# A change to a kernel

A Trainium2 kernel in Tile. Each change is traced through the code before it is run; then its result is given, and at the end why.

## The inputs

From the reference program:

~~~python
D_MODEL = 1024
BATCH = 1
SEQ = 1024
DEPTH = 2
HEAD_DIM = 64
NSA_HEADS = 8
NSA_GROUPS = 2
NSA_HPG = NSA_HEADS // NSA_GROUPS
CMP_BLOCK = 32
CMP_STRIDE = 16
CMP_HIDDEN = 256
SEL_BLOCK = 64
N_SEL = 8
WINDOW = 512
FORCE_BONUS = 1e4
DSA_HEADS = 8
IDX_HEADS = 4
IDX_DIM = 64
DSA_TOPK_MAX = 256
Q_BLOCK = 128
N_BUCKETS = 32
T5_MAX_DIST = 128
N_ATTN_HEADS = NSA_HEADS + DSA_HEADS
LRU_WIDTH = 512
LRU_BLOCKS = 8
LRU_BLOCK_DIM = LRU_WIDTH // LRU_BLOCKS
CONV_WIDTH = 4
LRU_C = 8.0
MLSTM_HEADS = 4
MLSTM_DIM = 128
MLSTM_WIDTH = MLSTM_HEADS * MLSTM_DIM
MLSTM_CHUNK = 64
PLE_DIM = 256
RMS_EPS = 1e-6
NEG = -1e30
N_EVEN = (DEPTH + 1) // 2
N_ODD = DEPTH // 2
NSA_WIDTH = NSA_HEADS * HEAD_DIM
DSA_WIDTH = DSA_HEADS * HEAD_DIM
NSA_KV = NSA_GROUPS * HEAD_DIM
ATTN_SPLITS = (NSA_WIDTH, 6 * NSA_KV, 3 * NSA_HEADS, NSA_WIDTH,
               DSA_WIDTH, HEAD_DIM, HEAD_DIM, IDX_HEADS * IDX_DIM, IDX_DIM, IDX_HEADS, DSA_WIDTH)
ATTN_IN = sum(ATTN_SPLITS)
~~~

The reference program's inputs, by name, type and shape:

~~~text
x: float32 [1, 1024, 1024]
p: float32 [2, 1, 1024, 256]
norm_g: float32 [2, 1024]
final_g: float32 [1024]
ple_w: float32 [2, 256, 1024]
ple_gate_w: float32 [2, 1024, 1024]
t5_table: float32 [32, 16]
attn_w_in: float32 [1, 1024, 3292]
attn_w_out: float32 [1, 1024, 1024]
cmp_pos_k: float32 [1, 32, 64]
cmp_w1_k: float32 [1, 2048, 256]
cmp_w2_k: float32 [1, 256, 64]
cmp_pos_v: float32 [1, 32, 64]
cmp_w1_v: float32 [1, 2048, 256]
cmp_w2_v: float32 [1, 256, 64]
rec_w_in: float32 [1, 1024, 3592]
rec_w_out: float32 [1, 1024, 1024]
lru_conv_w: float32 [1, 4, 512]
lru_conv_b: float32 [1, 512]
lru_wa: float32 [1, 8, 64, 64]
lru_ba: float32 [1, 512]
lru_wx: float32 [1, 8, 64, 64]
lru_bx: float32 [1, 512]
lru_lambda: float32 [1, 512]
mlstm_conv_w: float32 [1, 4, 1024]
mlstm_conv_b: float32 [1, 1024]
mlstm_b_i: float32 [1, 4]
mlstm_b_f: float32 [1, 4]
~~~

## The kernel

This version passes the check below. Parts that the changes do not touch are left out, as marked.

~~~python
import math
from contextlib import ExitStack
import numpy as np
import concourse.bass as bass
import concourse.tile as tile
from concourse import mybir
from concourse._compat import with_exitstack
F32 = mybir.dt.float32
F32R = mybir.dt.float32r
BF = mybir.dt.bfloat16
I32 = mybir.dt.int32
AF = mybir.ActivationFunctionType
OP = mybir.AluOpType
AX = mybir.AxisListType
S = 1024
D = 1024
KT = 8
NT = 8
BIG = 1e30
INF = 3e38
AHEAD, MID = 6, 2
STEPS = (2, 3)
BURST = 2000
WARM = 14
LOAD, PREP, POST = 1, 5, 10
LB = 5
GAP = 6
FIRST = 5
FILL = (0,) * 8 + (2, 2, 2, 2, 1)
LATE = ()
PT = 6
LATER = ((0, 30), (80, 30))
DELAY = (7, 4)
HOLD = {1: 4, 2: 5}
PRI = 0
TINY = 1.1754943508222875e-38
EPS = 1e-6
C_ID, C_W, C_CM, C_FORCE, C_ANY, C_TRI, C_LAST, C_MLC, C_END = 0, 128, 512, 640, 768, 769, 897, 1025, 1153
def rd(ap):
    return ap.bitcast(F32)
class Pinned:
    def __init__(self, tc, eng):
        self.tc, self.eng = tc, eng
    def __getattr__(self, name):
        def call(*args, **kw):
            return self.tc.keep_in_program_order(getattr(self.eng, name)(*args, **kw))
        return call
@with_exitstack
def trunk_kernel(ctx: ExitStack, tc: tile.TileContext, a, out):
    nc = tc.nc
    T, V, A, G = nc.tensor, nc.vector, nc.scalar, nc.gpsimd
    const = ctx.enter_context(tc.tile_pool(name="const", bufs=1))
    wq = nc.gpsimd
    h1 = ctx.enter_context(tc.tile_pool(name="h1", bufs=8))
    dram = ctx.enter_context(tc.tile_pool(name="dram", bufs=1, space=bass.MemoryType.DRAM))
    def wide(pool, shape, dt=F32, name="wide"):
        return pool.tile(list(shape), dt, name=name, tag="wide")
    def tmp(dt=F32, name="tmp", shape=(128, 512)):
        return tmpp.tile(list(shape), dt, name=name, tag="tmp")
    def mm2(name="mm2"):
        return psum.tile([128, 1024], F32, name=name, tag="mm", bufs=2)
    def mm1(name="mm1"):
        return psum.tile([128, 512], F32, name=name, tag="m1", bufs=3)
    def mmn(name):
        return psum.tile([128, 512], F32, name=name, tag="n1", bufs=1)
    scopes = {}
    def enter(name, **kw):
        scopes[name] = ExitStack()
        return scopes[name].enter_context(tc.tile_pool(name=name, reuse_waits="tile", **kw))
    def leave(*names):
        for n in names:
            scopes.pop(n).close()
    l0 = enter("l0", bufs=1)
    psum = enter("ps0", bufs=1, space=bass.MemoryType.PSUM)
    xp = enter("xp", bufs=1)
    rel = enter("rel", bufs=4)
    bigp = enter("big", bufs=7)
    wts, stage = enter("wts", bufs=3), 3
    small = enter("small", bufs=1)
    tmpp = enter("tmp0", bufs=5)
    def big(dt=F32, name="big", shape=(128, 1024)):
        return bigp.tile(list(shape), dt, name=name, tag="big")
    def key(dt=F32R, name="key"):
        return l0.tile([128, 1024], dt, name=name, tag="key", bufs=5)
    cst = const.tile([128, 128], F32, name="cst")
    cst0 = l0.tile([128, C_TRI - C_W], F32, name="cst0")
    ident = cst[:, C_ID:C_ID + 128]
    gn = const.tile([128, 3, KT], F32, name="gn")
    ones = const.tile([128, 1], F32, name="ones")
    V.memset(ones, 1.0)
    zero = const.tile([128, 1], F32, name="zero")
    V.memset(zero, 0.0)
    junkc = const.tile([128, 1], F32, name="junkc")
    lo, hi = slice(0, 64), slice(64, 128)
    def split(h, l, src, eng=V):
        A.activation(h, src, AF.Copy)
        eng.tensor_tensor(l, src, rd(h), op=OP.subtract)
    HALF = (slice(0, 512), slice(512, 1024))
    def square_sum(x, acc):
        sq = tmp(name="sq")[:, :x.shape[1]]
        A.activation(sq, x, AF.Square)
        if acc is None:
            return sq
        V.tensor_tensor(sq, acc, sq, OP.add)
        return sq
    def rstd(parts, table):
        ps = mmn("ps_ss")
        T = Pinned(tc, nc.tensor)
        n = parts[0].shape[1] // 128
        for t in range(n):
            for j, acc in enumerate(parts):
                T.matmul(ps[:, t:t + 1], acc[:, t * 128:(t + 1) * 128], ones, start=j == 0, stop=j == len(parts) - 1)
        v = small.tile([128, 3, n], F32, name="rs", bufs=2)
        V.tensor_scalar(v[:, 0], ps[:, :n], 1.0 / D, EPS, op0=OP.mult, op1=OP.add)
        if table:
# ... lines 116 to 121 left out
        for _ in range(1 if table else 3):
# ... lines 123 to 126 left out
    def along(v):
        r = mmn("ps_rs")
        for t in range(v.shape[1]):
            T.matmul(r[:, t * 128:(t + 1) * 128], v[:, t:t + 1].to_broadcast([128, 128]), ident, start=True, stop=True)
        return r
    def halves(pool, name):
        w = [wide(pool, (128, 2, 2, 512), F32R, name) for _ in range(KT // 2)]
        return [(w[k // 2][:, k % 2, 0], w[k // 2][:, k % 2, 1]) for k in range(KT)]
    def scaled(x, g, k, h, l):
        A.activation(h, x, AF.Copy, scale=gn[:, g, k:k + 1])
        V.scalar_tensor_tensor(l, x, gn[:, g, k:k + 1], rd(h), op0=OP.mult, op1=OP.subtract)
    def norms(acc, cols, rows, i, table=False, later=0):
        c = rstd(acc, table)
        V.tensor_copy(cols[:, i * 4:i * 4 + 4], c)
        with tc.high_priority(offset=-later):
            A.activation(rows[:, HALF[i]], along(c), AF.Copy)
    def weights(src, shape, dst=None, space=None):
        a, b = shape
        wh, wl = dst or (wts.tile([128, 1024], F32R, name="wh", tag="wh"),
                         wts.tile([128, 1024], F32R, name="wl", tag="wl"))
        step = max(1, 512 // b)
        for i in range(0, a, step):
            m = min(step, a - i) * b
            w = space or wts.tile([128, 512], F32, name="w", tag="w", bufs=stage)
            wq.dma_start(w[:, :m].rearrange("p (a b) -> p a b", b=b), src[:, i:min(a, i + step)])
            split(wh[:, i * b:i * b + m], wl[:, i * b:i * b + m], w[:, :m], G)
        return [(wh[:, i * b:i * b + b], wl[:, i * b:i * b + b]) for i in range(a)]
    def mm3(ps, wh, wl, xh, xl, first, last):
        T.matmul(ps, wh, xh, start=first, stop=False)
        T.matmul(ps, wh, xl, start=False, stop=False)
        T.matmul(ps, wl, xh, start=False, stop=last)
    def proj(src, X, nk=KT, w=None):
        w = w or weights(src, (nk, 128))
        ps = mm2("ps_proj")
        for c, sl in enumerate(HALF):
            for k in range(nk):
                mm3(ps[:, sl], *w[k], *X[c][k], k == 0, k == nk - 1)
        return ps
    def tokens(X, t, k):
        sl = slice(t % 4 * 128, t % 4 * 128 + 128)
        h, l = X[t // 4][k]
        return h[:, sl], l[:, sl]
    def pair(dt=F32R, n=("kh", "kl")):
        return big(dt, n[0]), big(dt, n[1])
    def times_norm(ps, scale=1.0):
        for sl in HALF:
            t = tmp(name="pn")
            V.scalar_tensor_tensor(t, ps[:, sl], scale, nrow[:, sl], op0=OP.mult, op1=OP.mult)
            yield sl, t
    def stack_q(ps, dst):
        for sl, t in times_norm(ps):
            for e in range(2):
                own, oth = slice(e * 64, e * 64 + 64), slice(64 - e * 64, 128 - e * 64)
                A.activation(dst[e][own, sl], t[own], AF.Copy)
                V.tensor_tensor(dst[e][oth, sl], t[own], rd(dst[e][own, sl]), OP.subtract)
    def stack_k(t, own, kh, kl):
        oth = slice(64 - own.start, 128 - own.start)
        A.activation(kh[own], t[own], AF.Copy)
        A.activation(kh[oth], t[own], AF.Copy)
        V.tensor_tensor(kl[own], t[own], rd(kh[own]), OP.subtract)
        V.tensor_tensor(kl[oth], t[own], rd(kh[own]), OP.subtract)
    def stack_hl(t, own, k, A=A, V=V):
        oth = slice(64 - own.start, 128 - own.start)
        A.activation(k[own], t[own], AF.Copy)
        V.tensor_tensor(k[oth], t[own], rd(k[own]), OP.subtract)
    nc.sync.dma_start(gn, a["gn"])
    nc.gpsimd.dma_start(cst, a["cst"][:, :C_W])
    wbx = xp.tile([128, 4224], F32R, name="wbx", tag="x")
    wb = []
    ncol = const.tile([128, NT], F32, name="ncol")
    nrow = const.tile([128, S], F32, name="nrow")
    A.activation(ncol[:, :1], zero, AF.Sqrt)
    X = [halves(h1, "x0") for _ in range(2)]
    xin, win = [], []
    def load_x(i, k):
        x = key(F32, "x") if len(xin) < 5 else big(name="x")
        xin.append(x.rearrange("p (a b) -> p a b", a=2))
        for j in range(0, 2, 1 if len(xin) == 1 else 2):
            m = 1 if len(xin) == 1 else 2
            nc.sync.dma_start(xin[-1][:, j:j + m], a["x"][k + j:k + j + m, :, HALF[i]].rearrange("k p s -> p k s"))
    def load_wb(w, n):
        w = w[:, :n * 348].rearrange("p (a b) -> p a b", a=n)
        nc.scalar.dma_start(w, a["wb"][:, len(win):len(win) + n, :])
        win.extend(w[:, j] for j in range(n))
    load_x(0, 0)
    for j in range(2):
        load_wb(wts.tile([128, 512], F32, name="w", tag="w", bufs=stage), 1)
    load_x(0, 2)
    load_wb(small.tile([128, 1024], F32, name="wb", tag="bt"), 2)
    load_x(0, 4)
    load_wb(big(name="wb"), 2)
    load_x(0, 6)
    load_wb(big(name="wb"), 2)
    for k in range(0, KT, 2):
        load_x(1, k)
    idle = rel.tile([128, 512], BF, name="idle", tag="relu")
    V.memset(idle, 0.0)
    ps = mmn("ps_idle")
    for _ in range(WARM):
        T.matmul(ps, idle[:, :128], idle, start=True, stop=True)
    PV, PA, PG = Pinned(tc, V), Pinned(tc, A), Pinned(tc, G)
    part = lambda i, k: xin[4 * i + k // 2][:, k % 2]
    def scale_tile(i, k):
        h, l = X[i][k]
        PA.activation(h, part(i, k), AF.Copy, scale=gn[:, 0, k:k + 1])
        PV.scalar_tensor_tensor(l, part(i, k), gn[:, 0, k:k + 1], rd(h), op0=OP.mult, op1=OP.subtract)
    def square(i, k, acc):
        sq = tmp(name="sq")
        PA.activation(sq, part(i, k), AF.Square)
        if acc is not None:
            PV.tensor_tensor(sq, acc, sq, OP.add)
        return sq
    for k in range(KT):
        b = wbx[:, k * 696:k * 696 + 696] if k < 6 else big(F32R, "wb")
        wb.append((b[:, :348], b[:, 348:696]))
        PA.activation(wb[k][0], win[k], AF.Copy)
        PG.tensor_tensor(wb[k][1], win[k], rd(wb[k][0]), op=OP.subtract)
        scale_tile(0, k)
    acc = None
    for k in range(KT):
        acc = square(0, k, acc)
        scale_tile(1, k)
    norms([acc], ncol, nrow, 0, True)
    acc = None
    for k in range(KT):
        acc = square(1, k, acc)
    norms([acc], ncol, nrow, 1, True)
    def fetched(c):
        wh, wl = (wts.tile([128, 1024], F32R, name=n, tag=n) for n in ("wh", "wl"))
        parts = []
        for i in range(2):
            sl = slice(i * 512, i * 512 + 512)
            w = wts.tile([128, 512], F32, name="w", tag="w", bufs=stage)
            PG.dma_start(w.rearrange("p (a b) -> p a b", b=128), a["wa"][c][:, i * 4:i * 4 + 4])
            def part(w=w, sl=sl):
                PA.activation(wh[:, sl], w, AF.Copy)
                PG.tensor_tensor(wl[:, sl], w, rd(wh[:, sl]), op=OP.subtract)
            parts.append(part)
        return [(wh[:, k * 128:k * 128 + 128], wl[:, k * 128:k * 128 + 128]) for k in range(KT)], parts
    def prefetch(c):
        w, parts = fetched(c)
        for f in parts:
            f()
        return w
    PG.dma_start(cst0, a["cst"][:, C_W:C_TRI])
    wi3 = [prefetch(c) for c in range(3)]
    tok = l0.tile([128, NT, 348], F32, name="tok")
    gate, wi = tok[:, :, 320:344], tok[:, :, 344:]
    banks = [m[:, sl] for m in (mm2("ps_tok"), mm2("ps_tok")) for sl in HALF] + [mm1("ps_tok") for _ in range(3)]
    for t in range(NT):
        ps = banks[t] if t < 7 else mm2("ps_tok")
        for k in range(KT):
            mm3(ps[:, :348], *tokens(X, t, k), *wb[k], k == 0, k == KT - 1)
        A.activation(tok[:, t], ps[:, :348], AF.Copy, scale=ncol[:, t:t + 1])
    A.activation(gate, gate, AF.Sigmoid)
    A.activation(junkc, gate[:, NT - 1, :1], AF.Exp)
    V.tensor_scalar(wi, wi, 0.0625, None, op0=OP.mult)
    sm = small.tile([128, 288], F32, name="sm")
    nc.sync.dma_start(sm, a["sm"])
    pos, w2 = sm[:, :32].rearrange("p (a b) -> p a b", a=2), sm[:, 32:288].rearrange("p (a b c) -> p a b c", a=2, b=2)
    t5 = tmp(name="t5", shape=(96, 32))
    nc.sync.dma_start(t5, a["t5"])
    tb = small.tile([96, 16], F32, name="tb")
    tbb = small.tile([97, 16], BF, name="tbb")
    tbp = small.tile([96, 16], BF, name="tbp")
    ohb = small.tile([97, 2, 383], BF, name="ohb", tag="bt")
    nc.gpsimd.dma_start(ohb, a["oh"])
    V.memset(tbb[96:97], BIG)
    V.tensor_tensor(tb, t5[:, 16:], t5[:, :16], OP.subtract)
    for c in range(3):
        V.tensor_copy(tbp, tb)
        V.tensor_copy(tbb[c * 32:c * 32 + 32], tbp[c * 32:c * 32 + 32])
        V.tensor_tensor(tb, tb, tbp, OP.subtract)
    bd = dram.tile([16, 128, 385], F32, name="bd")
    bd1 = dram.tile([16, 384], F32, name="bd1")
    ps = mm1("ps_b")
    T.matmul(ps[:16, :383], tbb, ohb[:, 1], start=True, stop=True)
    brow = tmp(name="brow", shape=(16, 384))
    A.activation(brow[:, :383], ps[:16, :383], AF.Copy)
    nc.sync.dma_start(bd1[:, :383], brow[:, :383])
    for g in range(0, 16, 4):
        nc.scalar.dma_start(bd[g:g + 4, :, :383].rearrange("h p c -> p h c"),
                          bd1[g:g + 4, :383].unsqueeze(0).to_broadcast([128, 4, 383]))
    biasc = l0.tile([128, 8, 120], F32, name="biasc")
    G.memset(biasc[:, :, :48], 0.0)
    G.memset(biasc[:, :, 63:], BIG)
    ps = mm1("ps_bc")
    for i in range(15):
        c = i - 8
        T.matmul(ps[:, i * 16:(i + 1) * 16], ohb[:, 0, 96 - 16 * c:224 - 16 * c], tbb, start=True, stop=True)
    for j, h in enumerate((0, 2, 1, 3)):
        A.activation(biasc[:, j:8:4, 48:63], ps[:, :240].rearrange("p (j h) -> p h j", h=16)[:, h:8:4], AF.Copy)
    chunks = list(range(7, 23)) + [3, 4, 6, 5]
    got = []
    qi = []
    for c in range(2):
        q2 = pair(n=("qi", "qi"))
        stack_q(proj(None, X, w=wi3[c]), q2)
        qi += q2
        got.append(fetched(chunks[c]))
        for f in got[c][1]:
            f()
    ps = proj(None, X, w=wi3[2])
    ki, kb = pair(), key()
    for sl, t in times_norm(ps):
        stack_k(t, lo, ki[0][:, sl], ki[1][:, sl])
        stack_hl(t, hi, kb[:, sl])
    ps_first = mm2("ps_proj")
    def first_projection():
        for c, sl in enumerate(HALF):
            for k in range(KT):
                mm3(ps_first[:, sl], *got[0][0][k], *X[c][k], k == 0, k == KT - 1)
                yield
    T = Pinned(tc, nc.tensor)
    between = first_projection()
    for _ in range(3):
        next(between)
    xall = xp.tile([128, 4224], F32, name="xall", tag="x")
    mall = l0.tile([128, 4224], BF, name="mall")
    xs, ms = {}, {}
    POOL = ()
    for t in range(2, NT):
        n = 128 * (t + 1)
        xs[t] = xall[:, 64 * t * (t + 1) - 384:64 * t * (t + 1) - 384 + n]
        ms[t] = mall[:, 64 * t * (t + 1) - 384:64 * t * (t + 1) - 384 + n]
        for h in range(4):
            for c in range(0, n, 512):
                m = min(512, n - c)
                ps = mm1("ps_idx")
                for i in range(2):
                    T.matmul(ps[:, :m], qi[h][:, t * 128:(t + 1) * 128], ki[i][:, c:c + m], start=i == 0, stop=i == 1)
                x = xs[t][:, c:c + m]
                e = V
                r = rel.tile([128, 512], F32, name="relu", tag="relu")
                PA.activation(r[:, :m], ps[:, :m], AF.Relu)
                if h == 0:
                    e.tensor_scalar(x, r[:, :m], wi[:, t, 0:1], None, op0=OP.mult)
                else:
                    e.scalar_tensor_tensor(x, r[:, :m], wi[:, t, h:h + 1], x, op0=OP.mult, op1=OP.add)
            next(between, None)
        if t == 3:
            got.append(fetched(chunks[2]))
# ... lines 369 to 371 left out
    T = nc.tensor
    qd = dram.tile([4, NT, 64, 2, 4, 128], F32, name="qd")
    zd = dram.tile([8, 128, S], F32, name="zd")
    ks, kw = [key(), key()], [key(), key()]
    def keys_of_groups(t, dst, sl):
        stack_hl(t, lo, dst[0][:, sl])
        stack_hl(t, hi, dst[1][:, sl])
    w1 = [[], []]
    def load_w1(w, tiles):
        for v in tiles:
            m = v.shape[1] // 256
            v = v.rearrange("p (a b) -> p a b", b=256)
            nc.sync.dma_start(v, a["w1"][w][:, len(w1[w]):len(w1[w]) + m, :])
            w1[w] += [v[:, i] for i in range(m)]
    def small_tiles():
        return [rel.tile([128, 512], F32, name="w1", tag="relu") for _ in range(4)]
    def weight_tiles():
        return [rd(wts.tile([128, 1024], F32R, name="w1", tag=n)[:]) for n in ("wh", "wl")]
    load_w1(0, small_tiles())
    ACT_T = (2, 5, 7)
    thr = const.tile([128, 6], F32, name="thr")
    for t in range(2, NT):
        V.memset(thr[:, t - 2:t - 1], 128 * (t + 1) - (511.5 if t in ACT_T else 255.5))
    cnt = const.tile([128, 6], F32, name="cnt")
    pre = const.tile([128, 6], I32, name="pre")
    cand = const.tile([128, 6], I32, name="cand")
    ncand = const.tile([128, 6], F32, name="ncand")
    keep = const.tile([128, 6], I32, name="keep")
    kth = const.tile([128, 6], F32, name="kth")
    junk = xp.tile([128, 1024], BF, name="junk")
    junka = xp.tile([128, 1024], mybir.dt.int8, name="junka")
    equal = const.tile([128, 1], F32, name="equal")
    PA.activation(equal, zero, AF.Sign)
    V.tensor_scalar(equal, equal, -1.0, 1.0, op0=OP.mult, op1=OP.add)
    bigc = const.tile([128, 1], F32, name="bigc")
    V.memset(bigc, BIG)
    def count(x, thresh, op, dst):
        PV.tensor_scalar(junk[:, :x.shape[1]], x, thresh, None, op0=op, op1=OP.add, accum_out=dst)
    def search_step(bit, fill):
        PV.tensor_scalar(cand, pre, 1 << bit, None, op0=OP.bitwise_xor)
        for t in range(2, NT):
            j = slice(t - 2, t - 1)
# ... lines 414 to 418 left out
        for f in fill:
            f()
        PV.tensor_tensor(keep, cnt, thr, OP.is_le)
        PV.copy_predicated(pre, keep, cand)
    def search_end():
        PV.tensor_scalar(ncand, pre.bitcast(F32), -1.0, None, op0=OP.mult)
        PV.tensor_tensor(kth, pre.bitcast(F32), ncand, OP.max)
        PV.tensor_scalar(kth, kth, TINY, None, op0=OP.is_ge)
        PV.tensor_tensor(kth, kth, pre.bitcast(F32), OP.mult)
    def choose(t):
        j = slice(t - 2, t - 1)
        n = 128 * (t + 1)
        w = big(name="tk")
        if t in ACT_T:
            k = kth[:, j]
            PV.tensor_scalar(w[:, :n], xs[t], k, INF, op0=OP.is_lt, op1=OP.mult)
            PV.tensor_tensor_reduce(w[:, :n], w[:, :n], xs[t], 1.0, INF, OP.add, OP.min, k)
        else:
            k = pre[:, j].bitcast(F32)
        PA.activation(junka[:, :n], xs[t], AF.Sign, bias=k, scale=-1.0, accum_out=cnt[:, j])
        PV.tensor_scalar(junk[:, :n], xs[t], k, None, op0=OP.is_equal)
        rank = w
        PV.tensor_tensor_scan(rank[:, :n], junk[:, :n], zero.to_broadcast([128, n]), 0.0, op0=OP.add, op1=OP.max)
        PV.scalar_tensor_tensor(cnt[:, j], rank[:, n - 1:n], equal, cnt[:, j], op0=OP.mult, op1=OP.add)
        PV.tensor_scalar(cnt[:, j], cnt[:, j], 0.5, 256.0 - n / 2, op0=OP.mult, op1=OP.add)
        PV.scalar_tensor_tensor(rank[:, :n], rank[:, :n], cnt[:, j], junk[:, :n], op0=OP.is_le, op1=OP.mult)
        PV.scalar_tensor_tensor(xs[t], xs[t], k, rank[:, :n], op0=OP.is_gt, op1=OP.add)
        A.activation(ms[t], xs[t], AF.Identity, bias=bigc, scale=-BIG)
    def store_q(c, q2, t0, n):
        for i in range(2):
            for e in range(2):
                nc.sync.dma_start(qd[c // 2, t0:t0 + n, :, i, (c % 2) * 2 + e, :].rearrange("t d q -> d t q"),
                                  rd(q2[i][e * 64:e * 64 + 64, :n * 128]).rearrange("d (t q) -> d t q", t=n))
    def half_proj(ps, w, i, out):
        for k in range(KT):
            mm3(ps, *w[k], *X[i][k], k == 0, k == KT - 1)
        V.tensor_tensor(out, ps, nrow[:, HALF[i]], OP.mult)
    def q_done(c, t):
        q2 = pair(n=("qst", "qst"))
        PA.activation(q2[0], t, AF.Copy)
        G.tensor_tensor(q2[1], t, rd(q2[0]), op=OP.subtract)
        store_q(c, q2, 0, NT)
    def z_done(c, t, part):
        PA.activation(t, t, AF.Silu)
        nc.sync.dma_start(zd[c, :, part], t)
    for t in range(2, NT):
        count(xs[t], 0.0, OP.is_ge, cnt[:, t - 2:t - 1])
    PV.tensor_scalar(pre, cnt, 255.5, -1.0, op0=OP.is_lt, op1=OP.mult)
    bits = list(range(30, -1, -1))
    ends = [[2], [7], [6], [5], [4, 3]]
    todo = []
    def evacuated(c, ps, part):
        t = big(name="qz")
        if c < 15:
            PV.scalar_tensor_tensor(t, ps, -0.125, nrow, op0=OP.mult, op1=OP.mult)
            return [lambda: q_done(c - 7, t)]
        PV.tensor_tensor(t[:, part], ps[:, part], nrow[:, part], OP.mult)
        return [lambda: z_done(c - 15, t[:, part], part)]
    for n, c in enumerate(chunks[:16]):
        part = slice(0, 512 if c in LATE else S)
        if c in LATE:
            ps = mm2("ps_z")
            for k in range(KT):
                mm3(ps[:, part], *got[n][0][k], *X[0][k], k == 0, k == KT - 1)
        else:
            ps = proj(None, X, w=got[n][0]) if n else ps_first
# ... lines 485 to 505 left out
    def blocks_of(w, ps):
        src = []
        for g in range(2):
            own = slice(g * 64, g * 64 + 64)
            k2 = big(name="kc2")
            PV.tensor_tensor(k2[lo], ps[own], nrow[own], OP.mult)
            PA.activation(k2[hi, :1023], k2[lo, 1:], AF.Copy)
            src.append(k2)
        for q in range(2):
            bt = big(name="blk")
            b = bt.rearrange("p (l g c) -> p l g c", l=8, g=2)
            PV.memset(b[:, :, :, 63:], 0.0)
            for g in range(2):
                k2 = src[g][:]
                win = bass.AP(tensor=k2.tensor, offset=k2.offset + q * 16, ap=[k2.ap[0], [2, 8], [16, 63]])
                PV.tensor_tensor(b[:, :, g, :63], win,
                                pos[:, w, q * 8:q * 8 + 8].unsqueeze(2).to_broadcast([128, 8, 63]), OP.add)
            blk[w].append(bt)
    kcs = l0.tile([128, 128], F32R, name="kcs")
    vc2 = l0.tile([128, 2, 128], F32, name="vc2")
    G.memset(vc2[lo, :, 64:], 0.0)
    G.memset(vc2[hi, :, :64], 0.0)
    def hidden(w):
        ps = mm1("ps_hid")
        for j in range(16):
            T.matmul(ps[:, :256], blk[w][j // 8][:, (j % 8) * 128:(j % 8) * 128 + 128], w1[w][j],
                     start=j == 0, stop=j == 15)
        return ps
    def compress(w, ps):
        hid = tmp(name="hid", shape=(128, 256))
        PA.activation(hid, ps[:, :256], AF.Tanh, scale=0.5)
        PV.scalar_tensor_tensor(hid, hid, 1.0, ps[:, :256], op0=OP.add, op1=OP.mult)
        yield
        pt = mm1("ps_hidt")
# ... lines 540 to 544 left out
        ps = mm1("ps_cmp")
        if w == 0:
            for c in range(2):
                T.matmul(ps[:64, :128], w2[:, 0, c, :], hidt[:, c, :], start=c == 0, stop=c == 1)
            stack_hl(ps[:, :128], lo, kcs, PA, PV)
        else:
            for c in range(2):
# ... lines 552 to 555 left out
    def first_keys(w, ps, dst, between=()):
        t = small.tile([128, 512], F32, name="kwp", tag="bt")
        for k in range(KT):
            mm3(ps, *w[k], *X[0][k], k == 0, k == KT - 1)
            for c in between[k:k + 1]:
                next(c, None)
        PV.tensor_tensor(t, ps, nrow[:, HALF[0]], OP.mult)
        keys_of_groups(t, dst, HALF[0])
    ps = proj(None, X, w=got[16][0])
# ... lines 565 to 569 left out
    ps = proj(None, X, w=got[17][0])
    load_w1(0, weight_tiles())
    blocks_of(1, ps)
    T = Pinned(tc, nc.tensor)
# ... lines 574 to 585 left out
    T = nc.tensor
# ... lines 587 to 589 left out
    def pieces(src, space=None):
        w = []
        for i in (0, 4):
            v = wts.tile([128, 2, 512], F32R, name="wf", tag="wf", bufs=2)
            w += weights(src[:, i:i + 4], (4, 128), (v[:, 0], v[:, 1]), space if i else None)
        return w
    psum = enter("ps1", bufs=1, space=bass.MemoryType.PSUM)
    wm = cst0[:, :384]
    def scores(t, g, h, q, keys, k0, far, near, scale, vi):
        n = 128 * (t + 1) - k0
        nf = max(0, 128 * (t - 1) - k0)
        L = small.tile([128, 1024], F32, name="L", bufs=LB)
        st = small.tile([128, 4], F32, name="st", bufs=8)
# ... lines 603 to 605 left out
        for c, m in zip(cut, np.diff(cut).tolist()):
            s = psum.tile([128, 512], F32, name="ps_s", tag="s", bufs=4)
# ... lines 608 to 627 left out
    def transposed(L, d, first):
        nk = d["t"] + 1 - d["k0"] // 128
        j = d["h"] % 2
        d["pt"] = []
        for b in range(0, nk, 4):
            m = min(4, nk - b)
            pt = psum.tile([128, 512], F32, name="ps_pt", tag="pt", bufs=3)
            for i in range(m):
                T.transpose(pt[:, i * 128:(i + 1) * 128], L[:, (b + i) * 128:(b + i + 1) * 128], ident)
            p = first["pt"][b // 4] if j else small.tile([128, 2, 512], F32, name="pt", bufs=PT)
            A.activation(p[:, j, :m * 128], pt[:, :m * 128], AF.Copy)
            d["pt"].append(p)
    def weighted(quad, O, last):
        d = quad[0]
        vi, c = d["vi"], 256 if d["vi"] == 4 else 0
        nk = d["t"] + 1 - d["k0"] // 128
        for i in reversed(range(nk)):
            for r in (1, 0):
                T.matmul(O[r * 64:r * 64 + 64, c:c + 256], tok[:, d["k0"] // 128 + i, vi * 64:vi * 64 + 64],
                         quad[2 * r]["pt"][i // 4][:, :, i % 4 * 128:i % 4 * 128 + 128],
                         start=False, stop=last and i == 0, skip_group_check=True)
    def compressed(g, t, q):
        s = psum.tile([128, 512], F32, name="ps_c", tag="s", bufs=4)
# ... lines 651 to 654 left out
        pc = small.tile([128, 4, 64], F32, name="pc")
        st = small.tile([128, 4, 4], F32, name="stc")
# ... lines 657 to 659 left out
        V.tensor_reduce(st[:, 0], pc, AX.X, OP.min)
        G.tensor_tensor(pc, pc, bc(st[:, 0]), op=OP.subtract)
        A.activation(pc, pc, AF.Exp, scale=-1.0)
        if t >= 4:
# ... lines 664 to 673 left out
        else:
            V.tensor_tensor(pc, pc, bc(st[:, 2]), OP.mult)
            V.scalar_tensor_tensor(pc, pc, TINY, pc, op0=OP.is_ge, op1=OP.mult)
            w = small.tile([128, 160], F32, name="imp")
# ... lines 678 to 688 left out
    def compressed_rows(pc):
        pt = psum.tile([128, 512], F32, name="ps_ct", tag="pt", bufs=3)
        for i in range(2):
            T.transpose(pt[:, i * 128:(i + 1) * 128], pc[:, 2 * i:2 * i + 2].rearrange("p h c -> p (h c)"), ident)
        p = small.tile([128, 256], F32, name="pct", bufs=1)
        A.activation(p, pt[:, :256], AF.Copy)
        return p
# ... lines 696 to 698 left out
    def load(p, t):
        u = Block()
        u.t, u.p, u.q = t, p, {}
        for g in (p, 2 + p):
            u.q[g] = small.tile([128, 2, 4, 128], F32R, name="q", bufs=4)
            for e in range(2):
                PS.dma_start(rd(u.q[g][e * 64:e * 64 + 64]), qd[g, t])
        for g in (p, 2 + p):
            if g not in bias:
                bias[g] = small.tile([128, 4, 256], F32, name="bias", bufs=4)
                PS.dma_start(bias[g], bass.AP(tensor=bd.tensor, offset=bd.offset + g * 4 * 128 * 385 + 127,
                                                     ap=[[384, 128], [128 * 385, 4], [1, 256]]))
        u.z = small.tile([128, 4, 128], F32, name="z")
# ... lines 712 to 714 left out
    def prepare(u):
# ... lines 716 to 720 left out
        same = lambda v: v
        u.cmp, sel = compressed(g, t, u.q[g])
        k0 = max(0, t - 4) * 128
        w0 = 0 if t >= 4 else 128
        win, chosen, dsa = [], [], []
        for h in range(4):
            mul = lambda b: gate[:, t, (g * 4 + h) * 3 + b:(g * 4 + h) * 3 + b + 1]
            near = bias[g][:, h, 256 - nn:]
            win.append(dict(g=g, h=h, keys=kw[g], k0=k0, near=near, scale=mul(2), vi=2 + g,
                            far=lambda x, y: (wm[:, w0 + x:w0 + y], same)))
            def sel_mask(near=near):
                nm = small.tile([128, 256], F32, name="nm", bufs=3)
                G.tensor_tensor(blocks(nm[:]), blocks(near),
                                sel[:, nf // 64:n // 64].unsqueeze(2).to_broadcast([128, 4, 64]), op=OP.add)
                return nm
# ... lines 736 to 742 left out
            def top_mask(near=near):
                nm = small.tile([128, 256], F32, name="nm", bufs=3)
                G.tensor_tensor(nm, near, ms[t][:, nf:n], op=OP.add)
                return nm
            dsa.append(dict(g=2 + g, h=h, keys=kb, k0=0, near=top_mask if t >= 2 else near, scale=None, vi=4,
                            far=lambda x, y: (ms[t][:, x:y], same)))
        u.heads = win + dsa + chosen
        for d in u.heads:
            d["t"], d["q"] = t, u.q[d["g"]]
    def begin(u):
        u.O = psum.tile([128, 512], F32, name="ps_o", tag="o", bufs=1)
        T.matmul(u.O[:, :256], vc2[:, u.p], u.cmpt, start=True, stop=False, skip_group_check=True)
    Y = [{}, {}]
    def finish(u):
        c, p = u.t // 4, u.p
        sl = slice(u.t % 4 * 128, u.t % 4 * 128 + 128)
        y = small.tile([128, 4, 128], F32, name="y")
        V.tensor_tensor(y, u.O.rearrange("p (a b) -> p a b", a=4), u.z, OP.mult)
        for i, k in enumerate((2 * p, 4 + 2 * p)):
            if k not in Y[c]:
                Y[c][k] = wide(h1, (128, 2, 2, 512), F32R, "y")
            h, l = Y[c][k][:, :, 0, sl], Y[c][k][:, :, 1, sl]
            A.activation(h, y[:, 2 * i:2 * i + 2], AF.Copy)
            G.tensor_tensor(l, y[:, 2 * i:2 * i + 2], rd(h), op=OP.subtract)
    def attention():
        order = [(p, t) for t in range(NT) for p in range(2)]
        nonlocal T
        T = Pinned(tc, nc.tensor)
        with tc.high_priority(offset=1000):
            blocks = [load(*order[0])]
        fw = pieces(a["wa"][6], small.tile([128, 512], F32, name="fill", bufs=1))
# ... lines 774 to 776 left out
        def projections():
            w = fw
            todo = [(kw, 6, 1), (ks, 5, 1)] + [(None, c, 1) for c in LATE]
            for n, (kind, c, i) in enumerate(todo):
                ps = psum.tile([128, 512], F32, name="ps_fill", tag="pt", bufs=3)
                t = small.tile([128, 512], F32, name="fill", bufs=1)
                for k in range(KT):
                    mm3(ps, *w[k], *X[i][k], k == 0, k == KT - 1)
                    if k < KT - 1:
                        yield
                if kind is None:
                    V.scalar_tensor_tensor(t, ps, 0.5, nrow[:, HALF[i]], op0=OP.mult, op1=OP.mult)
                    A.activation(ps, t, AF.Tanh)
                    V.scalar_tensor_tensor(t, ps, 1.0, t, op0=OP.add, op1=OP.mult)
                    nc.sync.dma_start(zd[c - 15, :, HALF[i]], t)
                else:
                    V.tensor_tensor(t, ps, nrow[:, HALF[i]], OP.mult)
                    keys_of_groups(t, kind, HALF[i])
                for _ in range(GAP):
# ... lines 796 to 802 left out
        def mask(j):
            if j < len(units):
                i, k = units[j]
                d = blocks[i].heads[k]
                if callable(d["near"]):
                    d["near"] = d["near"]()
        mask(0)
        mask(1)
        for j in range(len(units) + AHEAD):
            if j == FIRST:
                T = nc.tensor
# ... lines 814 to 843 left out
        return nonlocal_w[0]
    wq = PS = Pinned(tc, nc.sync)
    first = attention()
    wq = nc.sync
    T = nc.tensor
    leave("ps1", "att", "l0")
    h2 = ctx.enter_context(tc.tile_pool(name="h2", bufs=8, reuse_waits="tile"))
    Y = [[(Y[c][k // 2 * 2][:, k % 2, 0], Y[c][k // 2 * 2][:, k % 2, 1]) for k in range(KT)] for c in range(2)]
    def sub_layer_end(l, Y, xin, consume, first=None):
# ... lines 853 to 860 left out
        pe = ple.tile([128, 2, 2, 2, 512], F32R, name="pe")
        P = [[(pe[:, c, k, 0], pe[:, c, k, 1]) for k in range(2)] for c in range(2)]
# ... lines 863 to 869 left out
        accs = [None, None]
        def gated(c, ps, pp, i, lo, n, acc, last=False):
            x = xo[c][:, i * 512 + lo:i * 512 + lo + n]
            h, l = (rd(v[:, lo:lo + n]) for v in x1[i][c])
            if last:
                s = tmp(name="sg")[:, :n]
# ... lines 876 to 878 left out
                V.tensor_tensor(x, x, s, OP.add)
                return [acc, square_sum(x, None)]
            A.activation(x, ps, AF.Sigmoid)
            V.tensor_tensor(x, pp, x, OP.mult)
            V.tensor_tensor(x, x, h, OP.add)
            V.tensor_tensor(x, x, l, OP.add)
            return square_sum(x, acc)
        def embed(pp, w, i, sl=slice(0, 512)):
            for k in range(2):
                mm3(pp, *w[k], *(x[:, sl] for x in P[i][k]), k == 0, k == 1)
        def gate_sum(ps, w, i, sl=slice(0, 512)):
            for k in range(KT):
                mm3(ps, *w[k], *(x[:, sl] for x in x1[i][k]), k == 0, k == KT - 1)
        def embed_weights(c):
            v = ple.tile([128, 2, 256], F32R, name="wple", bufs=2)
            return weights(a["plew"][l, c], (2, 128), (v[:, 0], v[:, 1]))
        held = {}
        def hold(c):
            dst = None
            if c < 6:
                v = wide(h1, (128, 2, 1024), F32R, "wg")
                dst = v[:, 0], v[:, 1]
            v = ple.tile([128, 2, 256], F32R, name="wheld", bufs=4)
            held[c] = weights(a["plew"][l, c], (2, 128), (v[:, 0], v[:, 1])), weights(a["gatew"][l, c], (KT, 128), dst)
        def both_weights(c):
            return embed_weights(c), weights(a["gatew"][l, c], (KT, 128))
# ... lines 905 to 920 left out
        done, rest = [], []
        def close(i, lo, n, acc):
            steps = consume(i, lo, n, xo, xpair, acc if lo else [acc])
            if l:
                next(steps)
                rest.append(steps)
                return
            with tc.high_priority(offset=-LATER[i][0]):
                next(steps)
                with tc.high_priority(offset=-LATER[i][1]):
                    next(steps, None)
        for i, lo, n in ((0, 0, 512), (1, 0, 512)) if l == 0 else ((0, 0, 512), (1, 0, 256), (1, 256, 256)):
            acc, sl = accs[i][:, lo:lo + n], slice(lo, lo + n)
            cs = (4, 5, 6, 7) if i == 0 else (6, 7, 4, 5)
            for c in cs:
# ... lines 936 to 940 left out
                if rest and c == cs[-1]:
                    next(rest[-1], None)
                acc = gated(c, t[:, :n], pp[:, :n], i, lo, n, acc, c == 5 and lo > 0)
            done.append((i, lo, n, acc))
        close(*done.pop())
        for steps in rest:
            next(steps, None)
    xd = dram.tile([KT, 128, S], F32, name="xd")
    X = []
    def next_layer(i, lo, n, x, xpair, acc):
        X.append(halves(h2, "x1n"))
        for c in range(KT):
            nc.sync.dma_start(xd[c, :, HALF[i]], x[c][:, HALF[i]])
            scaled(x[c][:, HALF[i]], 1, c, *X[i][c])
        c = rstd(acc, False)
        V.tensor_copy(ncol[:, i * 4:i * 4 + 4], c)
        yield
        A.activation(nrow[:, HALF[i]], along(c), AF.Copy)
    wts, stage = enter("wts", bufs=2), 2
    psum = enter("ps2", bufs=1, space=bass.MemoryType.PSUM)
# ... lines 961 to 968 left out
    vx = l1.tile([128, NT, 4, 129], F32, name="vx")
    G.memset(vx[:, :, :, 128:], 1.0)
    lif = l1.tile([128, NT, 8], F32, name="lif")
# ... lines 972 to 978 left out
    for half in range(2):
        for grp in range(2):
            n = 264 - 8 * grp
            for t in range(half * 4, half * 4 + 4):
                ps = mm1("ps_v")
                for k in range(KT):
                    mm3(ps[:, :n], *tokens(X, t, k), *rb[grp][k], k == 0, k == KT - 1)
                A.activation(vx[:, t, 2 - 2 * grp:4 - 2 * grp, :128], ps[:, :256].rearrange("p (h e) -> p h e", h=2),
                             AF.Copy, scale=ncol[:, t:t + 1])
                if grp == 0:
                    V.tensor_scalar(lif[:, t], ps[:, 256:264], ncol[:, t:t + 1], None, op0=OP.mult)
    cst1 = l1.tile([128, C_END - C_TRI], F32, name="cst1")
    nc.sync.dma_start(cst1, a["cst"][:, C_TRI:])
    vec = l1.tile([128, 3, 4], F32, name="vec")
    nc.sync.dma_start(vec, a["vecs"])
    cw = l1.tile([128, 12, 5], F32, name="cw")
    nc.sync.dma_start(cw[:, :4], a["convc"])
    nc.sync.dma_start(cw[:, 4:], a["convd"])
    bif = l1.tile([128, 8], F32, name="bif")
    nc.sync.dma_start(bif, bass.AP(tensor=a["bif"].tensor, offset=a["bif"].offset, ap=[[0, 128], [1, 8]]))
    def softplus_of_minus(f, w):
        V.tensor_scalar(w[:, 0], f, -1.0, None, op0=OP.mult)
# ... lines 1001 to 1013 left out
    QK = 0.25 * 128 ** -0.5
    N32 = NT * 4
    lf = l1.tile([128, NT, 4], F32, name="lf")
    li = l1.tile([128, NT, 4], F32, name="li")
# ... lines 1018 to 1033 left out
    bm = l1.tile([128, 2, N32], F32, name="bm")
    ps = mm1("ps_bm")
    T.matmul(ps[:, :N32], cst1[:, C_TRI - C_TRI:C_TRI - C_TRI + 128], flat(lf), start=True, stop=True)
    V.tensor_copy(bm[:, 0], ps[:, :N32])
    ps = mm1("ps_m")
# ... lines 1039 to 1041 left out
    ps = mm1("ps_last")
    T.matmul(ps[:, :2 * N32], cst1[:, C_LAST - C_TRI:C_LAST - C_TRI + 128], flat(bm), start=True, stop=True)
    lastv = l1.tile([128, 2, N32], F32, name="lastv")
    V.tensor_copy(flat(lastv), ps[:, :2 * N32])
    b_, m_, bl_, ml_ = bm[:, 0], bm[:, 1], lastv[:, 0], lastv[:, 1]
    gt = l1.tile([128, 6, N32], F32, name="gt")
    PREV, U, AS, WK, KEEP, EMN = range(6)
    mp = l1.tile([128, N32], F32, name="mp")
    V.memset(mp[:, :4], 0.0)
    V.tensor_copy(mp[:, 4:], ml_[:, :N32 - 4])
    V.tensor_tensor(gt[:, U], b_, m_, OP.subtract)
    V.tensor_tensor(gt[:, PREV], gt[:, U], mp, OP.add)
    V.tensor_tensor(gt[:, AS], flat(li), b_, OP.subtract)
    V.tensor_tensor(gt[:, WK], bl_, ml_, OP.subtract)
    V.tensor_tensor(gt[:, KEEP], gt[:, WK], mp, OP.add)
    V.tensor_tensor(gt[:, WK], gt[:, WK], gt[:, AS], OP.add)
# ... lines 1058 to 1062 left out
    def rec(dt=F32, name="rec"):
        return rgp.tile([128, 512], dt, name=name, tag="rec", bufs=4)
    def conv(ps, c, half, x):
        w = tmp(name="cin", shape=(128, 515))
        if half:
            V.tensor_tensor(w, ps[:, 509:], nrow[:, 509:], OP.mult)
        else:
            V.memset(w[:, :3], 0.0)
            V.tensor_tensor(w[:, 3:], ps[:, :512], nrow[:, :512], OP.mult)
        A.activation(x, w[:, 3:], AF.Identity, bias=cw[:, c, 4:5], scale=cw[:, c, 3:4])
        for i in range(3):
            V.scalar_tensor_tensor(x, w[:, i:i + 512], cw[:, c, i:i + 1], x, op0=OP.mult, op1=OP.add)
        return x
    s8 = softplus_of_minus(vec[:, 2], l1.tile([128, 5, 4], F32, name="spl"))
    V.tensor_scalar(s8, s8, -8.0, None, op0=OP.mult)
    V.tensor_scalar(vec[:, 1], vec[:, 1], 0.5, None, op0=OP.mult)
    v = rgp.tile([128, 2, 1024], F32R, name="gws")
# ... lines 1080 to 1085 left out
    for c in range(4):
        ps = proj(a["ra"][c], X)
        late = []
        for half, sl in enumerate(HALF):
# ... lines 1090 to 1092 left out
            if half == 0:
                ahead = proj(a["ra"][4 + c], X)
            pg = [mm1("ps_g"), mmn("ps_g") if half else mm1("ps_g")]
            for i in range(2):
                mm3(pg[i], *gws[i * 4 + c], xh, xl, True, True)
            A.activation(r[:, sl], pg[0], AF.Sigmoid, bias=vec[:, 0, c:c + 1])
            late.append(pg[1])
# ... lines 1100 to 1119 left out
    C = l1.tile([128, 4, 129], F32, name="C")
    ht = [wide(h1, (128, 2, S), F32, "ht") for _ in range(2)]
    ht = [ht[c // 2][:, c % 2] for c in range(4)]
    for t in range(NT):
# ... lines 1124 to 1127 left out
        for h in range(4):
            T.matmul(pu[:, h * 128:(h + 1) * 128], col(U, h).to_broadcast([128, 128]), ident, start=True, stop=True)
        e = small.tile([128, 512], F32, name="e", tag="e")
        V.tensor_tensor(h4(e[:]), h4(pu[:]), cst1[:, C_MLC - C_TRI:C_MLC - C_TRI + 128].unsqueeze(1).to_broadcast([128, 4, 128]), OP.add)
# ... lines 1132 to 1134 left out
        for h in range(4):
            T.matmul(pS[:, h * 128:(h + 1) * 128], qk[4 + h][:, sl], qk[h][:, sl], start=True, stop=True)
        V.scalar_tensor_tensor(e, pS, QK, e, op0=OP.mult, op1=OP.mult)
        num = small.tile([128, 4, 129], F32, name="num")
        for p in range(2):
            if t:
                pi = mm1("ps_i")
                for h in (2 * p, 2 * p + 1):
                    o = pi[:, (h % 2) * 256:(h % 2) * 256 + 129]
                    T.matmul(o, qk[h][:, sl], C[:, h], start=True, stop=True)
                    A.activation(num[:, h], o, AF.Copy, scale=col(PREV, h))
            pn = mm1("ps_n")
            for h in (2 * p, 2 * p + 1):
                T.matmul(pn[:, (h % 2) * 256:(h % 2) * 256 + 129], e[:, h * 128:(h + 1) * 128], vx[:, t, h],
                         start=True, stop=True)
            pnv = pn.rearrange("p (h e) -> p h e", h=2)[:, :, :129]
            nv = num[:, 2 * p:2 * p + 2]
# ... lines 1152 to 1155 left out
        d = small.tile([128, 2, 4], F32, name="den")
# ... lines 1157 to 1166 left out
        if t < NT - 1:
# ... lines 1168 to 1170 left out
            kw_ = small.tile([128, 512], F32, name="kw", tag="e")
            V.tensor_tensor(h4(kw_[:]), h4(pk[:]), gt[:, WK, t * 4:t * 4 + 4].unsqueeze(2).to_broadcast([128, 4, 128]), OP.mult)
            for p in range(2):
                pc = mm1("ps_C")
                for h in (2 * p, 2 * p + 1):
                    o = pc[:, (h % 2) * 256:(h % 2) * 256 + 129]
                    T.matmul(o, kw_[:, h * 128:(h + 1) * 128], vx[:, t, h], start=True, stop=True)
                    if t:
                        V.scalar_tensor_tensor(C[:, h], C[:, h], col(KEEP, h), o, op0=OP.mult, op1=OP.add)
# ... lines 1180 to 1183 left out
    Y = [[], []]
# ... lines 1185 to 1203 left out
    leave("tmpo", "small", "tmp2", "l1")
    def finish_all(i, lo, n, x, xpair, acc):
        sl = slice(i * 512 + lo, i * 512 + lo + n)
        v = rstd(acc, sl.stop == S)
        last = sl.stop == S
        mine = (1, 4, 6) if last else (0, 2, 4, 6) if lo == 0 and n < 512 else range(KT)
# ... lines 1210 to 1233 left out
_NAMES = ["x", "p", "gn", "cst", "oh", "sm", "t5", "wa", "wb", "w1", "wo", "plew", "gatew",
# ... lines 1235 to 1260 left out
def _layout(i):
    o = {}
    tiles = lambda w: w.reshape(-1, 128, w.shape[-1])
# ... lines 1264 to 1278 left out
    gates = gates.reshape(-1, 24)
    wb = np.concatenate([cols(896, 128), cols(1152, 128), cols(2392, 64), gates, cols(2776, 4)], 1)
    o["wb"] = tiles(wb).transpose(1, 0, 2)
    o["w1"] = np.stack([i["cmp_w1_k"][0], i["cmp_w1_v"][0]]).reshape(2, 16, 128, 256).transpose(0, 2, 1, 3)
    sm = np.zeros((128, 288), np.float32)
# ... lines 1284 to 1286 left out
    o["t5"] = np.concatenate([np.tile(i["t5_table"], (3, 1)), np.tile(i["t5_table"][31], (96, 1))], 1)
# ... lines 1288 to 1303 left out
def kernel(**inputs):
# ... lines 1305 to 1308 left out
    for name, arr in _layout({k: np.asarray(v) for k, v in inputs.items()}).items():
        arrays[f"in_{name}_dram"] = arr
        aps[name] = nc.dram_tensor(f"in_{name}_dram", arr.shape, mybir.dt.from_np(arr.dtype), kind="ExternalInput").ap()
    out = nc.dram_tensor("out_0_dram", (KT, 128, S), F32, kind="ExternalOutput").ap()
# ... lines 1313 to 1318 left out
~~~

## The check

Each version is built for the chip and then run in the instruction-level simulator with its race detector on. The run must end, and the outputs must be finite and agree with the reference within bounds. A version can fail by a data race, a semaphore race, a deadlock, NaN or inf, wrong values, a read of memory that it has not written, or a refusal by the build. The simulator fills memory that was never written with NaN and refuses most reads of bytes that still belong to an earlier tile. Tile gives a tile its slot at its first write; tiles of one tag take their slots in the order in which the code first writes them, while other ready work may be reordered; a deadlock over slots is found when the kernel is built.

## Change 1, to the kernel above

~~~diff
--- before.py
+++ after.py
@@ -22,6 +22,7 @@
 STEPS = (2, 3)
 BURST = 2000
 WARM = 14
+BRIDGE = 6
 LOAD, PREP, POST = 1, 5, 10
 LB = 5
 GAP = 6
@@ -221,9 +222,9 @@
         load_x(1, k)
     idle = rel.tile([128, 512], BF, name="idle", tag="relu")
     V.memset(idle, 0.0)
-    ps = mmn("ps_idle")
+    ps_idle = mmn("ps_idle")
     for _ in range(WARM):
-        T.matmul(ps, idle[:, :128], idle, start=True, stop=True)
+        T.matmul(ps_idle, idle[:, :128], idle, start=True, stop=True)
     PV, PA, PG = Pinned(tc, V), Pinned(tc, A), Pinned(tc, G)
     part = lambda i, k: xin[4 * i + k // 2][:, k % 2]
     def scale_tile(i, k):
@@ -240,17 +241,17 @@
         b = wbx[:, k * 696:k * 696 + 696] if k < 6 else big(F32R, "wb")
         wb.append((b[:, :348], b[:, 348:696]))
         PA.activation(wb[k][0], win[k], AF.Copy)
-        PG.tensor_tensor(wb[k][1], win[k], rd(wb[k][0]), op=OP.subtract)
+        if k < 4:
+            PG.tensor_tensor(wb[k][1], win[k], rd(wb[k][0]), op=OP.subtract)
         scale_tile(0, k)
-    acc = None
+        if k >= 4:
+            PV.tensor_tensor(wb[k][1], win[k], rd(wb[k][0]), OP.subtract)
+    squares = [None, None]
     for k in range(KT):
-        acc = square(0, k, acc)
+        squares[0] = square(0, k, squares[0])
         scale_tile(1, k)
-    norms([acc], ncol, nrow, 0, True)
-    acc = None
     for k in range(KT):
-        acc = square(1, k, acc)
-    norms([acc], ncol, nrow, 1, True)
+        squares[1] = square(1, k, squares[1])
     def fetched(c):
         wh, wl = (wts.tile([128, 1024], F32R, name=n, tag=n) for n in ("wh", "wl"))
         parts = []
@@ -270,12 +271,22 @@
         return w
     PG.dma_start(cst0, a["cst"][:, C_W:C_TRI])
     wi3 = [prefetch(c) for c in range(3)]
+    T = Pinned(tc, nc.tensor)
     tok = l0.tile([128, NT, 348], F32, name="tok")
     gate, wi = tok[:, :, 320:344], tok[:, :, 344:]
     banks = [m[:, sl] for m in (mm2("ps_tok"), mm2("ps_tok")) for sl in HALF] + [mm1("ps_tok") for _ in range(3)]
+    for k in range(KT):
+        for t in range(4):
+            mm3(banks[t][:, :348], *tokens(X, t, k), *wb[k], k == 0, k == KT - 1)
+        if k < 2:
+            for _ in range(BRIDGE):
+                T.matmul(ps_idle, idle[:, :128], idle, start=True, stop=True)
+    T = nc.tensor
+    for i in range(2):
+        norms([squares[i]], ncol, nrow, i, True)
     for t in range(NT):
         ps = banks[t] if t < 7 else mm2("ps_tok")
-        for k in range(KT):
+        for k in range(KT if t >= 4 else 0):
             mm3(ps[:, :348], *tokens(X, t, k), *wb[k], k == 0, k == KT - 1)
         A.activation(tok[:, t], ps[:, :348], AF.Copy, scale=ncol[:, t:t + 1])
     A.activation(gate, gate, AF.Sigmoid)
~~~

### Trace

1. The diff, hunk by hunk.
- `BRIDGE = 6` is a new constant.
- `ps` becomes `ps_idle` for the 14 warm-up matmuls (tag n1, bufs=1, one PSUM bank).
- In the `wb` loop, the low part `wb[k][1]` stays on PG for k 0..3. For k 4..7 it moves to PV, issued after `scale_tile(0, k)`.
- The two square chains (tag tmp, bufs=5) now run one after the other, and both `norms` calls move down. `squares[0]` and `squares[1]` carry the sums.
- `T` becomes Pinned after `wi3`. A k-outer loop fills `banks[0..3]`, with 6 idle matmuls after k=0 and after k=1. `T` is then restored, the norms run, and the old token loop does no matmuls for t<4.

2. Does the rename lose a tile or capture a wrong name? `ps_idle` is written by the warm-up and later by the bridge. Nothing between them rebinds `ps_idle` or `idle`. `rstd` makes its own local `T`, while `mm3` and `along` read the outer `T`, so the token loop is pinned and `along` gets `nc.tensor`. The inner `def part` in `fetched` is local and does not replace the outer `part` lambda that `square` uses. The outer `acc` is gone, and printed later uses of `acc` are parameters or locals. The names resolve.

3. Is the moved subtraction legal and fed? `PV.tensor_tensor(wb[k][1], win[k], rd(wb[k][0]), OP.subtract)` reads two SBUF tensors starting at partition 0 and writes an SBUF F32R tile. `scale_tile` already writes F32R from the Vector engine. The inputs at k=4 are `win[4]`, filled by the third-to-last and later `load_wb` DMAs into `big` tiles, and `wb[4][0]`, written by `PA.activation` earlier in the same trip. Correction on the DMAs: six columns-blocks come as 1,1,2,2,2, so win[4] and win[5] are in the first `big` and win[6] and win[7] in the second. All eight are covered. Both inputs start in the same quadrant, so the two-input hang in the Trainium skill's VectorE page does not arise. The cross-engine order PA to PV to PE is between tile accesses that Tile tracks.

4. Could the `big` tag run out? Of the eight `load_x` calls, five take `key` tiles and three take `big`. `load_wb` takes two more, and wb[6] and wb[7] take two. That is 7 of 7 with no further first write before releases. The `qi` pairs come later and need the x and win tiles back. Those are released by the squares, scales and subtractions, none of which waits for PE. The count is unchanged.

5. Could the tmp tag deadlock? The first chain writes sq0..sq7, each freed once the next add reads it. After k=7 one tile, `squares[0]`, stays live until the `ps_ss` matmul. The second chain at k=0 takes one tile; at k=1 it holds the old and the new one, so three are live of five. A middle trip, k=4, is the same, and at k=7 it ends with two live. Slots come from a free pool, so the live `squares[0]` does not block a rotation. The next tmp tile, `t5`, can take a free slot too.

6. Does holding `squares[0]` longer close a cycle? Its reader is the pinned matmul in `rstd`, now behind the 8×4×3 = 96 token matmuls plus 12 idle ones. Those need X[0][0..7] and wb[0..7]. Producers are PA copies, the `scale_tile` writes on PA and PV for every k, and the `wb` subtractions on PG for k<4 and on PV for k>=4, all issued in the `wb` loop before any square. None of them needs tmp, n1 or an output of PE. No cycle there.

7. n1 with one slot: first writes go ps_idle, ps_ss for i=0, ps_rs for i=0, ps_ss for i=1, ps_rs for i=1. The last access of `ps_idle` is the sixth bridge matmul at k=1, before `ps_ss` in pinned order. Do any pinned matmuls after it need ncol? No; in the first layer ncol is read only by `A.activation(tok[:, t], ...)`. ps_rs is freed by the nrow activation, so the second ps_ss can proceed. Whether PA work can block it: the prefetch activations need only `w` tiles and their DMAs. With tag w bufs=3, the first two `w` tiles are released by wb[0] and wb[1] subtractions, which stay on PG ahead of the prefetch in PG order. Closed. The inside of `rstd` is partly left out; its arguments are the same kind as before.

8. PSUM groups. `banks[0..3]` are the halves of two mm tiles, each 1024 fp32 = 4 KiB, so each half of 512 fp32 is exactly one 2 KiB bank. Four accumulation groups are open together. Does a start clear another's bits? The Trainium skill's PSUM page limits the clear to the bank × quadrants written, so a start at t=1 leaves bank 0's bits alone. For t=0: k=0 starts, k=1..6 add, k=7 stops on `wl`×`xh`. The idle matmuls use `start=True` in the n1 bank only, a ninth-free layout: 4 + 3 + 1 = 8 banks. A read of a bank while PE writes it? `A.activation` for t=0 comes after the stop, and it shares no bank with t=1.

9. The later loop: t=0..3 use `range(0)`, so the banks are not restarted. t=4..6 fill the three m1 tiles with X[1]. t=7 asks for a third mm tile, whose slot is freed by the t=0 and t=1 activations. Those need ncol[:, 0:2], written by `norms` for i=0, which precedes. ncol[:, 4:8] comes from i=1 in time for t=4. tokens(X, t, k) for t<4 index `X[0]`, whose columns t·128..t·128+127 are written by `scale_tile(0, k)`.

10. The `idle` tile sits in tag relu, bufs=4, for a little longer. The next relu-tag writes wait for at most one slot and belong to later scoring; the memset writes it before the first read. All bridge operands are written.

11. Values: every token output adds its 24 products in the same k order, and the squares sum in the same order. `norms` receives `[squares[i]]`, matching its half. Nothing changes numerically.

12. Weighing. No fault was found. The riskiest new access is the set of four interleaved groups with bridge matmuls into the held n1 bank; the separate 2 KiB banks from `banks = [m[:, sl] ...]` close it. The held `squares[0]` is closed by three live tiles against `bufs=5`. The forecast is that the version passes, with a small remainder for the left-out part of `rstd`.

Verdict before the run: it passes the check (chance of passing: 90 in 100).

### Result

The version passed the check.

## Why change 1 passed

A near version deadlocked:

~~~text
DeadlockException: Deadlock detected!
Tile ps_ss_226 (needed by I-227, InstMatmult from kernel.py::47) is waiting for a slot of tag 'n1' of pool 'ps0' (bufs=1); all of that tag's slots are held by ps_idle_138.
If the tiles on a line above must be live at the same time, raise bufs= for their tag or give some of them another tag.
  line 1325, in kernel: with tile.TileContext(nc) as tc:
~~~

From that version to this one:

~~~diff
--- before.py
+++ after.py
@@ -247,13 +247,10 @@
         if k >= 4:
             PV.tensor_tensor(wb[k][1], win[k], rd(wb[k][0]), OP.subtract)
-    acc = None
+    squares = [None, None]
     for k in range(KT):
-        acc = square(0, k, acc)
+        squares[0] = square(0, k, squares[0])
         scale_tile(1, k)
-    norms([acc], ncol, nrow, 0, True)
-    acc = None
     for k in range(KT):
-        acc = square(1, k, acc)
-    norms([acc], ncol, nrow, 1, True)
+        squares[1] = square(1, k, squares[1])
     def fetched(c):
         wh, wl = (wts.tile([128, 1024], F32R, name=n, tag=n) for n in ("wh", "wl"))
@@ -286,4 +283,6 @@
                 T.matmul(ps_idle, idle[:, :128], idle, start=True, stop=True)
     T = nc.tensor
+    for i in range(2):
+        norms([squares[i]], ncol, nrow, i, True)
     for t in range(NT):
         ps = banks[t] if t < 7 else mm2("ps_tok")
~~~

The change could most easily break at tag `n1`, which has `bufs=1`. `ps_idle` takes its one slot at the warm-up, and the bridge line `T.matmul(ps_idle, ...)` keeps that tile in use until after k=1 of the new token loop. `rstd` asks for the same tag with `mmn("ps_ss")` and writes it through its own `Pinned(tc, nc.tensor)`. The bridge matmuls are pinned on the same engine, so code order is their order.

In the near version `norms([acc], ncol, nrow, 0, True)` stood ahead of the bridge. `ps_ss` then had to be written first but needed the slot that `ps_idle` could give up only after the later bridge matmuls. The message names this: `ps_ss_226`, needed by I-227, waits on `n1` of `ps0`, held by `ps_idle_138`.

In this version `norms([squares[i]], ncol, nrow, i, True)` comes after the loop. All 12 bridge matmuls precede the first `ps_ss`, and the five `n1` tiles follow one another: `ps_idle`, `ps_ss`, `ps_rs`, `ps_ss`, `ps_rs`. Holding `squares[0]` leaves enough slots: the second chain needs only three live tiles of the five in `tmp`, `squares[0]` included. The deciding rule, one slot against pinned program order, comes from the code and the message. The simulator pass shows nothing about a chip; that was not run.

The trace in hindsight. The forecast was right. Step 7 decided it: the last access of `ps_idle` is a bridge matmul at k=1, before `ps_ss` in pinned order. Step 12 ranked the four interleaved groups as the riskiest access, while the near version's message points at the slot of step 7. Two false statements are in step 3. The first is "filled by the third-to-last and later `load_wb` DMAs". `win[4]` comes from the fourth of five calls, the second-to-last; the step then gives the right split itself. The second is "six columns-blocks": the split 1,1,2,2,2 is five calls that bring eight blocks, as the step's own "All eight are covered" says. The other counts hold: 96 token matmuls, 12 idle ones, 7 `big` tiles, 8 banks, 24 products. The pass settles the doubt about slot cycles through the left-out part of `rstd`, which steps 7 and 12 left open.

To carry over. When a change gives an existing single-slot tile later uses on a pinned engine, list every tile of that tag that is first written after it and check that its first write on that engine comes after the last of those uses in code order.
